# Start-up of the first retention head: the first two weight units and first two activation blocks split finer across DMA, ScalarE, VectorE and TensorE

A Trainium2 kernel in raw Bass, reviewed for correctness before it was run.

## The reference

~~~python
import jax, jax.numpy as jnp
from jax import lax
import numpy as np
D_MODEL = 2048
BATCH = 1
SEQ = 256
DEPTH = 2
PLE_DIM = 256
N_MIXERS = 2
RET_HEADS = 8
RET_QK_DIM = D_MODEL // RET_HEADS
RET_V_DIM = 2 * D_MODEL // RET_HEADS
RET_PROJ = 2 * RET_HEADS * RET_QK_DIM + 2 * RET_HEADS * RET_V_DIM
RET_CHUNK = 128
ROPE_BASE = 10000.0
POOL_WIDTH = 2 * D_MODEL
POOL_WINDOWS = (2, 4, 8, 16)
POOL_GROUPS = len(POOL_WINDOWS)
POOL_GROUP_DIM = POOL_WIDTH // POOL_GROUPS
N_RET_LAYERS = (DEPTH + 1) // 2
N_POOL_LAYERS = DEPTH // 2
NORM_EPS = 1e-6
GN_EPS = 1e-5
kernel_name = "retnet_pool_interleaved_hybrid"
def rms_norm(x, gain):
    x32 = x.astype(jnp.float32)
    y = x32 * lax.rsqrt(jnp.mean(x32 * x32, axis=-1, keepdims=True) + NORM_EPS)
    return (y * gain.astype(jnp.float32)).astype(x.dtype)
def rotate_pairs(x, cos, sin):
    xr = x.reshape(x.shape[:-1] + (x.shape[-1] // 2, 2))
    x0, x1 = xr[..., 0], xr[..., 1]
    out = jnp.stack([x0 * cos - x1 * sin, x1 * cos + x0 * sin], axis=-1)
    return out.reshape(x.shape)
def retention_branch(xn, w_in, w_out):
    b, s, _ = xn.shape
    h, dk, dv, c = RET_HEADS, RET_QK_DIM, RET_V_DIM, RET_CHUNK
    n = s // c
    f32 = jnp.float32
    q, k, v, g = jnp.split(xn @ w_in, [h * dk, 2 * h * dk, 2 * h * dk + h * dv], axis=-1)
    q = q.reshape(b, s, h, dk).astype(f32)
    k = k.reshape(b, s, h, dk).astype(f32)
    v = v.reshape(b, s, h, dv).astype(f32)
    pos = jnp.arange(s, dtype=f32)
    freq = ROPE_BASE ** (-jnp.linspace(0.0, 1.0, dk // 2, dtype=f32))
    ang = pos[:, None] * freq[None, :]
    cos = jnp.cos(ang)[None, :, None, :]
    sin = jnp.sin(ang)[None, :, None, :]
    q = rotate_pairs(q, cos, sin)
    k = rotate_pairs(k, cos, sin) * (dk ** -0.5)
    log_gamma = jnp.log1p(-(2.0 ** (-5.0 - jnp.arange(h, dtype=f32))))
    idx = jnp.arange(c, dtype=f32)
    diff = idx[:, None] - idx[None, :]
    inner_decay = jnp.where(diff[None] >= 0,
                            jnp.exp(jnp.maximum(diff, 0.0)[None] * log_gamma[:, None, None]),
                            0.0)
    q_decay = jnp.exp((idx + 1.0)[:, None] * log_gamma[None, :])
    k_decay = jnp.exp((c - 1.0 - idx)[:, None] * log_gamma[None, :])
    chunk_decay = jnp.exp(c * log_gamma)
    qc = q.reshape(b, n, c, h, dk)
    kc = k.reshape(b, n, c, h, dk)
    vc = v.reshape(b, n, c, h, dv)
    scores = jnp.einsum('bnihd,bnjhd->bnhij', qc, kc) * inner_decay
    y_inner = jnp.einsum('bnhij,bnjhv->bnihv', scores, vc)
    def step(state, inp):
        q_n, k_n, v_n = inp
        y = jnp.einsum('bihd,bhdv->bihv', q_n, state) * q_decay[None, :, :, None]
        state = state * chunk_decay[None, :, None, None] + jnp.einsum(
            'bjhd,bjhv->bhdv', k_n * k_decay[None, :, :, None], v_n)
        return state, y
    state0 = jnp.zeros((b, h, dk, dv), f32)
    _, y_cross = lax.scan(step, state0, (jnp.moveaxis(qc, 1, 0), jnp.moveaxis(kc, 1, 0),
                                         jnp.moveaxis(vc, 1, 0)))
    y = (y_inner + jnp.moveaxis(y_cross, 0, 1)).reshape(b, s, h, dv)
    mu = jnp.mean(y, axis=-1, keepdims=True)
    var = jnp.mean(jnp.square(y - mu), axis=-1, keepdims=True)
    y = ((y - mu) * lax.rsqrt(var + GN_EPS)).reshape(b, s, h * dv).astype(xn.dtype)
    return (jax.nn.silu(g) * y) @ w_out
def pool_branch(xn, w_in, w_group, scale, w_out):
    b, s, _ = xn.shape
    u, g = jnp.split(xn @ w_in, 2, axis=-1)
    u32 = u.astype(jnp.float32)
    csum = jnp.cumsum(u32, axis=1)
    t = jnp.arange(s)
    outs = []
    for gi, w in enumerate(POOL_WINDOWS):
        lo, hi = gi * POOL_GROUP_DIM, (gi + 1) * POOL_GROUP_DIM
        c_g = csum[..., lo:hi]
        c_lag = jnp.pad(c_g, ((0, 0), (w, 0), (0, 0)))[:, :s]
        cnt = jnp.minimum(t + 1, w).astype(jnp.float32)[None, :, None]
        outs.append((c_g - c_lag) / cnt - u32[..., lo:hi])
    d = jnp.stack(outs, axis=2).astype(xn.dtype)
    mixed = jnp.einsum('bsgc,gce->bsge', d, w_group).reshape(b, s, POOL_WIDTH) * scale
    return (mixed * jax.nn.silu(g)) @ w_out
def setup_inputs(seed: int = 0) -> dict:
    key = jax.random.key(seed)
    ks = jax.random.split(key, 16)
    nrm = jax.random.normal
    f32 = jnp.float32
    x = nrm(ks[0], (BATCH, SEQ, D_MODEL), f32)
    p = nrm(ks[1], (DEPTH, BATCH, SEQ, PLE_DIM), f32)
    ret_norm = 1.0 + 0.02 * nrm(ks[2], (N_RET_LAYERS, D_MODEL), f32)
    ret_w_in = nrm(ks[3], (N_RET_LAYERS, D_MODEL, RET_PROJ), f32) * D_MODEL ** -0.5
    ret_w_out = nrm(ks[4], (N_RET_LAYERS, RET_HEADS * RET_V_DIM, D_MODEL), f32) * (RET_HEADS * RET_V_DIM) ** -0.5
    pool_norm = 1.0 + 0.02 * nrm(ks[5], (N_POOL_LAYERS, D_MODEL), f32)
    pool_w_in = nrm(ks[6], (N_POOL_LAYERS, D_MODEL, 2 * POOL_WIDTH), f32) * D_MODEL ** -0.5
    pool_w_group = nrm(ks[7], (N_POOL_LAYERS, POOL_GROUPS, POOL_GROUP_DIM, POOL_GROUP_DIM), f32) * POOL_GROUP_DIM ** -0.5
    pool_scale = 1.0 + 0.1 * nrm(ks[8], (N_POOL_LAYERS, POOL_WIDTH), f32)
    pool_w_out = nrm(ks[9], (N_POOL_LAYERS, POOL_WIDTH, D_MODEL), f32) * POOL_WIDTH ** -0.5
    ple_norm = 1.0 + 0.02 * nrm(ks[10], (DEPTH, D_MODEL), f32)
    ple_w_gate = nrm(ks[11], (DEPTH, D_MODEL, D_MODEL), f32) * D_MODEL ** -0.5
    ple_w_proj = nrm(ks[12], (DEPTH, PLE_DIM, D_MODEL), f32) * PLE_DIM ** -0.5
    final_norm = 1.0 + 0.02 * nrm(ks[13], (D_MODEL,), f32)
    return {"x": x, "p": p, "ret_norm": ret_norm, "ret_w_in": ret_w_in, "ret_w_out": ret_w_out,
            "pool_norm": pool_norm, "pool_w_in": pool_w_in, "pool_w_group": pool_w_group,
            "pool_scale": pool_scale, "pool_w_out": pool_w_out, "ple_norm": ple_norm,
            "ple_w_gate": ple_w_gate, "ple_w_proj": ple_w_proj, "final_norm": final_norm}
def reference(x, p, ret_norm, ret_w_in, ret_w_out, pool_norm, pool_w_in, pool_w_group,
              pool_scale, pool_w_out, ple_norm, ple_w_gate, ple_w_proj, final_norm):
    h = x
    for i in range(DEPTH):
        j = i // N_MIXERS
        if i % N_MIXERS == 0:
            h = h + retention_branch(rms_norm(h, ret_norm[j]), ret_w_in[j], ret_w_out[j])
        else:
            h = h + pool_branch(rms_norm(h, pool_norm[j]), pool_w_in[j], pool_w_group[j],
                                pool_scale[j], pool_w_out[j])
        gate = jax.nn.sigmoid(rms_norm(h, ple_norm[i]) @ ple_w_gate[i])
        h = h + gate * (p[i] @ ple_w_proj[i])
    return rms_norm(h, final_norm)
_drawn_inputs = setup_inputs
def setup_inputs(seed=0):
    import zlib
    import numpy as np
    out = dict(_drawn_inputs(seed))
    spreads = {}
    factors = {'ret_norm': 2.847, 'pool_norm': 5.36, 'ple_norm': 50.847, 'final_norm': 7.686}
    for name, (base, spread) in spreads.items():
        noise = np.random.default_rng([zlib.crc32(name.encode()), seed]).standard_normal(out[name].shape)
        drawn = base * np.exp(spread * noise) if base else spread * noise
        out[name] = __import__('jax').numpy.asarray(drawn.astype(out[name].dtype))
    for name, factor in factors.items():
        out[name] = (out[name] * factor).astype(out[name].dtype)
    return out
~~~

## The kernel before

This version passed the check below.

Parts that the change does not touch are left out, as marked.

~~~python
from contextlib import ExitStack
import concourse.bass as bass
from concourse import mybir
F32 = mybir.dt.float32
F32R = mybir.dt.float32r
I32 = mybir.dt.int32
U16 = mybir.dt.uint16
ALU = mybir.AluOpType
ACT = mybir.ActivationFunctionType
AX = mybir.AxisListType
P = 128
D = 2048
TT = 2
SEQ = TT * P
COL = 512
NC = D // COL
KD = D // P
HEADS = 8
DK = D // HEADS
WINDOWS = (2, 4, 8, 16)
GROUPS = len(WINDOWS)
GDIM = 2 * D // GROUPS
KG = GDIM // P
KP = 2
NORM_EPS = 1e-6
GN_EPS = 1e-5
UNIT = 2
PIECE = 4
RING = 4
RAW = 4
KD_U = KD // UNIT
RO_U = COL // P // UNIT
PO_U = KG // UNIT
HEAD_U = 3 * KD_U + NC * RO_U
GROUP_U = 4 * KD_U + 2 * PO_U + NC * PO_U
EMB_U = NC
GATE_U = NC * KD_U
RET0 = 0
RET1 = 3 * KD_U
CLOSE_A = RET1 + (HEADS - 1) * HEAD_U
POOL0 = CLOSE_A + EMB_U + NC * RO_U + GATE_U
POOL1 = POOL0 + 4 * KD_U + 2 * PO_U
CLOSE_B = POOL1 + (GROUPS - 1) * GROUP_U
UNITS = CLOSE_B + EMB_U + NC * PO_U + GATE_U
PIECES = UNITS * UNIT // PIECE
STAGES = 5
MAGIC = 0x5F3759DF
NEWTON = 3
LAST = ((0, 0, COL, "C"), (1, 0, COL, "C"))
RS_STEPS = 3 + 3 * NEWTON
HEAD_STEPS = 3 + RS_STEPS
O_RET = (HEADS - 2) * NC
WARM = 18
PAD = WINDOWS[-1] // 2
WINDOW_STEPS = 5
U_FIRST = (KD_U + 3, 2 * KD_U + 3)
U_LATER = (2 * KD_U - 2, 3 * KD_U - 2)
LANDING = 7
TURNS = 2 * (HEADS - 1)
FIRST = [(p, k) for k in range(4) for p in "AC"] + [("A", k) for k in range(4, KD_U)] + [("C", k) for k in range(4, KD_U)]
FIRST_X = {FIRST.index(("A", k)): k for k in range(1, KD_U)}
# ... lines 62 to 69 left out
def trunk(nc, stream, x, xT, pT, gains, pool_scale, final_gain, rope, decay, wider, counts, ident, out):
    with ExitStack() as ctx:
        def sb(name, shape, dt):
            return ctx.enter_context(nc.sbuf_tensor(name, shape, dt))
        def sem(name):
            return ctx.enter_context(nc.semaphore(name))
# ... lines 76 to 89 left out
        LINE = 512
# ... lines 91 to 108 left out
        ARENA_KB = 48
# ... lines 110 to 124 left out
        v_lo = at("v_lo", 36, [P, TT, COL], F32R)
        xT_raw = at("xT_raw", 24, [P, KD + KD * SEQ], F32)
        gain0 = xT_raw[:, 0:KD]
        def x_cols(k0, k1):
            return slice(KD + k0 * SEQ, KD + k1 * SEQ)
        yn = at("yn", 40, [P, TT, COL], F32)
# ... lines 131 to 135 left out
        dT_hi = at("dT_hi", 8, [P, KG, SEQ], F32R)
        dT_lo = at("dT_lo", 16, [P, KG, SEQ], F32R)
        gm = at("gm", 24, [P, 2, TT, COL], F32)
        sums = [nc.alloc_sbuf_tensor_at(f"sums{i}", [P, 4, PAD + SEQ], F32,
                                        offset=arena0 + 32 * 1024 + i * 4 * (PAD + SEQ) * 4) for i in range(2)]
        d_tmp = sums[0][:, :, PAD:]
        wide = at("wide", 43, [P, GROUPS * (GROUPS - 1)], F32)
        inv = at("inv", 44, [P, GROUPS, SEQ], F32)
        fgain = at("fgain", 32, [P, D], F32)
        acc = {n: [ctx.enter_context(nc.psum_tensor(f"acc{n}{t}", [P, COL], F32)) for t in range(TT)] for n in "ABC"}
        side = [ctx.enter_context(nc.psum_tensor(f"side{b}", [P, COL], F32)) for b in range(2)]
        w_landed = [sem(f"w_landed{s}") for s in range(RAW)]
        w_first = [sem(f"w_first{b}") for b in range(UNIT)]
        xT_landed = [sem(f"xT_landed{c}") for c in range(NC + 1)]
        first_hi = sem("first_hi")
        first_lo = sem("first_lo")
        x0_hi = sem("x0_hi")
        x0_ready = sem("x0_ready")
        zero_ready = sem("zero_ready")
        gain_landed = sem("gain_landed")
        x_landed = [sem(f"x_landed{c}") for c in range(NC)]
        p_landed = sem("p_landed")
        rope_landed = sem("rope_landed")
        dec_landed = sem("dec_landed")
        idn_landed = sem("idn_landed")
# ... lines 161 to 163 left out
        stored = sem("stored")
        hi_ready = sem("hi_ready")
        lo_ready = sem("lo_ready")
        unit_used = sem("unit_used")
        p_hi = sem("p_hi")
        p_split = sem("p_split")
# ... lines 170 to 216 left out
        rs_tile = sem("rs_tile")
        fin_tile = sem("fin_tile")
        h_tile = sem("h_tile")
        dve_step = sem("dve_step")
        block = ctx.enter_context(nc.Block())
        @block.sync
        def _(sp):
            def x_chunk(c):
                sp.dma_start(h[:, :, c * COL:(c + 1) * COL],
                             x[:, c * COL:(c + 1) * COL].rearrange("(t p) d -> p t d", p=P)).then_inc(x_landed[c], 16)
            def piece(s):
                sp.dma_start(w_raw[:, s, :], stream[s, :, :]).then_inc(w_landed[s], 16)
            for b in range(UNIT):
                sp.dma_start(w_raw[:, 0, b * COL:(b + 1) * COL], stream[0, :, b * COL:(b + 1) * COL]).then_inc(w_first[b], 16)
            sp.dma_start(w_raw[:, 0, UNIT * COL:], stream[0, :, UNIT * COL:]).then_inc(w_landed[0], 16)
            def xT_part(c):
                cols = x_cols(4 * c, 4 * c + 4)
                sp.dma_start(xT_raw[:, cols], xT[:, cols]).then_inc(xT_landed[c + 1], 16)
            rounds = stream.rearrange("(i s) p n -> i s p n", s=RAW)
            def next_round(i, s):
                sp.wait_ge(lo_ready, i * (2 * RAW) + (2 * s + 2 - 2 * RAW))
                sp.dma_start(w_raw[:, s, :], rounds[i, s, :, :]).then_inc(w_landed[s], 16)
            piece(1)
            xT_part(1)
            x_chunk(0)
            piece(2)
            x_chunk(1)
# ... lines 244 to 249 left out
            next_round(1, 1)
            sp.dma_start(ropec[:], rope[0]).then_inc(rope_landed, 16)
            sp.dma_start(ropes[:], rope[1]).then_inc(rope_landed, 16)
            next_round(1, 2)
            next_round(1, 3)
            def transpose_halves():
                for t in range(TT):
                    sp.dma_start_transpose(halvesT[:, :, t * P:(t + 1) * P],
                                           halves[:, t, :, :].rearrange("p two n -> p (two n)")).then_inc(halvesT_landed, 16)
            def pieces(u0, u1, loop, n, turns):
                for q in range(u0 // 2, u1 // 2):
                    for j, u in enumerate(turns):
                        if u == 2 * q - u0:
                            sp.wait_ge(halves_ready, n + (2 * j + 2))
                            sp.sem_inc(turn_begun, 1)
                            transpose_halves()
                    next_round(loop + q // RAW, q % RAW)
# ... lines 267 to 273 left out
            pieces(CLOSE_B, UNITS, 0, 0, ())
            sp.wait_ge(out_v, 2)
            sp.wait_ge(out_a, 2)
            sp.dma_start(out[0:P, :], emb[:, 0, :]).then_inc(stored, 16)
            sp.wait_ge(out_v, 3)
            sp.wait_ge(out_a, 3)
            sp.dma_start(out[P:, 0:2 * COL], emb[:, 1, 0:2 * COL]).then_inc(stored, 16)
            sp.wait_ge(out_v, 4)
            sp.dma_start(out[P:, 3 * COL:], emb[:, 1, 3 * COL:]).then_inc(stored, 16)
            sp.wait_ge(stored, 4 * 16)
        @block.gpsimd
        def _(pool):
            pool.wait_ge(xT_landed[NC], 16)
            pool.dma_start(idn[:], ident).then_inc(idn_landed, 16)
            pool.dma_start(gain[:], gains).then_inc(gain_landed, 16)
# ... lines 289 to 298 left out
        def _(pe):
# ... lines 300 to 309 left out
            def unit(u, base, pair, hi, lo, k0, first, last, seg=0):
                pe.wait_ge(lo_ready, base + (u + 1))
                for t in range(TT):
                    mm = products(t, (seg + u) % RING, pair, hi, lo, k0, first, last)
                mm.then_inc(unit_used, 1)
            def transpose4(src, tiles):
                for j in range(4):
                    for t in range(TT):
                        mm = pe.transpose(side[j // 2][:, (j % 2) * SEQ + t * P:(j % 2) * SEQ + (t + 1) * P],
                                          src(t)[:, tiles + j * P:tiles + (j + 1) * P], idn[:])
                return mm
            def h_transposes(stage, c):
                pe.wait_ge(h_ready, NC * (stage - 1) + c + 1)
# ... lines 323 to 331 left out
            def scores(hd):
                pe.wait_ge(qkT_ready, hd + 1)
                for keys, queries, o in ((slice(0, P), slice(0, SEQ), 0), (slice(P, SEQ), slice(P, SEQ), SEQ)):
                    for j in range(2):
                        st = side[0][:, o:o + queries.stop - queries.start]
                        kh, kl = qkT_hi[:, 2 + j, keys], qkT_lo[:, 2 + j, keys]
                        qh, ql = qkT_hi[:, j, queries], qkT_lo[:, j, queries]
                        pe.matmul(st, kh, qh, start=j == 0, stop=False)
                        pe.matmul(st, kh, ql, start=False, stop=False)
                        mm = pe.matmul(st, kl, qh, start=False, stop=j == 1)
                mm.then_inc(st_done, 1)
            def values(hd):
                pe.wait_ge(pr_ready, hd + 1)
                pe.wait_ge(v_ready, hd + 1)
                for b, cols, t, a, e in ((0, slice(0, P), 0, True, True), (1, slice(P, SEQ), 0, True, False),
                                         (1, slice(SEQ, SEQ + P), 1, False, True)):
                    pe.matmul(side[b][:], pr_hi[:, cols], v_hi[:, t, :], start=a, stop=False)
                    pe.matmul(side[b][:], pr_hi[:, cols], v_lo[:, t, :], start=False, stop=False)
                    mm = pe.matmul(side[b][:], pr_lo[:, cols], v_hi[:, t, :], start=False, stop=e)
                mm.then_inc(y_done, 1)
            def first_unit():
                for b in range(UNIT):
                    wh = w_hi[:, 0, b * COL:(b + 1) * COL]
                    wl = w_lo[:, 0, b * COL:(b + 1) * COL]
                    pe.wait_ge(x0_hi, b + 1)
                    pe.wait_ge((first_hi, hi_ready)[b], 1)
                    for t in range(TT):
                        pe.matmul(acc["A"][t][:], xa_hi[:, b, t * P:(t + 1) * P], wh, start=b == 0, stop=False)
                    pe.wait_ge(x0_ready, b + 1)
                    for t in range(TT):
                        pe.matmul(acc["A"][t][:], xa_lo[:, b, t * P:(t + 1) * P], wh, start=False, stop=False)
                    pe.wait_ge((first_lo, lo_ready)[b], 1)
                    for t in range(TT):
                        mm = pe.matmul(acc["A"][t][:], xa_hi[:, b, t * P:(t + 1) * P], wl, start=False, stop=False)
                mm.then_inc(unit_used, 1)
            def first_head():
                first_unit()
                for u, (pair, k) in enumerate(FIRST):
                    if u in FIRST_X:
                        pe.wait_ge(x0_ready, (k + 1) * UNIT)
                    if u:
                        unit(u, RET0, pair, xa_hi, xa_lo, k * UNIT, k == 0, k == KD_U - 1)
                    if u == 13:
                        pe.wait_ge(idn_landed, 16)
                        qk_transposes(0)
                for k in range(KD_U):
                    unit(2 * KD_U + k, RET0, "B", xa_hi, xa_lo, k * UNIT, k == 0, k == KD_U - 1)
                    if k == 1:
                        scores(0)
                    if k == 4:
                        values(0)
            def head(hd, base):
                pe.wait_ge(qk_read, hd)
                for u in range(KD_U):
                    unit(u, base, "A", xa_hi, xa_lo, u * UNIT, u == 0, u == KD_U - 1)
                pe.wait_ge(v_ready, hd)
                for u in range(KD_U):
                    unit(KD_U + u, base, "C", xa_hi, xa_lo, u * UNIT, u == 0, u == KD_U - 1)
                pe.wait_ge(g_read, hd)
                pe.wait_ge(yT_ready, hd)
# ... lines 392 to 403 left out
                for u in range(KD_U):
                    unit(2 * KD_U + o + u, base, "B", xa_hi, xa_lo, u * UNIT, u == 0, u == KD_U - 1)
                    if u == 4:
                        values(hd)
# ... lines 408 to 461 left out
            def close(layer, base, seg, ou):
# ... lines 463 to 492 left out
                for u in range(EMB_U, last):
# ... lines 494 to 509 left out
                    for cc in range(NC):
                        if u == EMB_U + ou * (cc + 1):
                            h_transposes(2 * layer + 1, cc)
                        if cc < NC - 1 and layer == 0 and u == EMB_U + NC * ou + KD_U * (cc + 1) + 1:
                            h_transposes(2, cc)
            pe.wait_ge(zero_ready, 1)
            for _i in range(WARM):
                pe.matmul(side[0][:], junk[:, 0, 0:P], junk[:, 0, :], start=True, stop=True)
            first_head()
            with pe.Fori(1, HEADS) as hd:
# ... lines 520 to 522 left out
            with pe.Fori(1, GROUPS) as g:
                group(g, g * GROUP_U + (POOL1 - GROUP_U), False, POOL1 % RING)
            close(1, CLOSE_B, CLOSE_B % RING, PO_U)
            for i, (t, a, n, pair) in enumerate(LAST):
                for k in range(KD_U - RING, KD_U):
                    if i == 0:
                        pe.wait_ge(lo_ready, UNITS - KD_U + k + 1)
                    mm = products(t, (UNITS - KD_U + k) % RING, pair, xb_hi, xb_lo, k * UNIT, False, k == KD_U - 1, a, n)
                mm.then_inc(tile_done, 1)
        @block.scalar
        def _(act):
            def split_hi(u, base, seg, landings):
                r = (seg + u) % (2 * RAW)
                if u % 2 == 0 or (isinstance(base, int) and base + u == 1):
                    act.wait_ge(w_landed[r // 2], landings(u))
                if not (isinstance(base, int) and base + u < RING):
                    act.wait_ge(unit_used, base + (u + 1 - RING))
                act.copy(w_hi[:, r % RING, :], w_raw[:, r // 2, (r % 2) * 1024:(r % 2 + 1) * 1024]).then_inc(hi_ready, 1)
            def landed(base):
                return lambda u: ((base + u) // (2 * RAW) + 1) * 16
            def squares(stage, c):
                if stage * NC + c:
                    act.wait_ge(ssq_ready, stage * NC + c)
                if stage == 0:
                    act.wait_ge(x_landed[c], 16)
                for t in range(TT):
                    sq = act.activation(junk[:, t, :], h[:, t, c * COL:(c + 1) * COL],
                                        ACT.Square, accum_out=ssq[:, stage, t, c:c + 1])
                sq.then_inc(ssq_ready, 1)
            def stream_hi(stage, c):
                hi = xb_hi if stage % 2 else xa_hi
                act.wait_ge(hT_done, NC * (stage - 1) + c + 1)
                for j in range(4):
                    k = 4 * c + j
                    cp = act.activation(hi[:, k, :], side[j // 2][:, (j % 2) * SEQ:(j % 2 + 1) * SEQ], ACT.Copy,
                                        scale=gain[:, stage, k:k + 1])
                    if j % 2:
                        cp.then_inc(hT_hi, 1)
            def x0_hi_part(k):
                act.wait_ge(xT_landed[k // 2 if k < 4 else k // 4 + 1], 16)
                act.activation(xa_hi[:, k, :], xT_raw[:, x_cols(k, k + 1)], ACT.Copy, scale=gain0[:, k:k + 1]).then_inc(x0_hi, 1)
            def first_unit_hi():
                for b in range(UNIT):
                    x0_hi_part(b)
                    act.wait_ge(w_first[b], 16)
                    act.copy(w_hi[:, 0, b * COL:(b + 1) * COL], w_raw[:, 0, b * COL:(b + 1) * COL]
                             ).then_inc((first_hi, hi_ready)[b], 1)
            def v_hi_part(hd, done):
                act.wait_ge(unit_used, done)
                for t in range(TT):
                    act.activation(v_hi[:, t, :], acc["C"][t][:], ACT.Copy, scale=rs[:, 0, t:t + 1]).then_inc(v_hi_ready, 1)
            def pr_hi_part(hd):
                act.wait_ge(pr_whole, hd + 1)
                act.copy(pr_hi[:], pr[:]).then_inc(pr_hi_ready, 1)
            def halves_of(src):
                for t in range(TT):
                    act.copy(halves[:, t, :, :], src[:, t, :].bitcast(U16).rearrange("p (n two) -> p two n", two=2)
                             ).then_inc(halves_ready, 1)
            def words_of(n, dst):
                act.wait_ge(halvesT_landed, n * (16 * TT) + 16 * TT)
                for i in range(2):
                    act.copy(dst[:].bitcast(U16).rearrange("p k (n two) -> p two k n", two=2)[:, i, :, :],
                             halvesT[:, 4 * i:4 * i + 4, :]).then_inc(words_ready, 1)
            def qk_halves(hd):
                act.wait_ge(qk_ready, hd + 1)
                halves_of(qk)
            def qk_words(hd):
# ... lines 590 to 592 left out
                for b in range(2):
                    act.copy(qkT_hi[:, 2 * b:2 * b + 2, :], words[:, 2 * b:2 * b + 2, :]).then_inc(qkT_hi_ready, 1)
            def y_halves(hd):
                act.wait_ge(y_gated, hd + 1)
                halves_of(yn)
            def y_words(hd):
# ... lines 599 to 601 left out
                for b in range(2):
                    act.copy(oT_hi[:, 2 * b:2 * b + 2, :], words[:, 2 * b:2 * b + 2, :]).then_inc(yT_hi, 1)
            def qkT_hi_part(hd):
                act.wait_ge(qkT_done, hd + 1)
# ... lines 606 to 608 left out
            def g_sigmoid(hd, done):
                act.wait_ge(unit_used, done)
                for t in range(TT):
                    act.activation(sig[:, t, :], acc["B"][t][:], ACT.Sigmoid, scale=rs[:, 0, t:t + 1]).then_inc(sig_ready, 1)
            def y_hi_part(hd):
                act.wait_ge(yT_done, 1)
# ... lines 615 to 617 left out
            def emb_out(layer, c, base):
                act.wait_ge(unit_used, base + c + 1)
                for t in range(TT):
                    cp = act.copy(emb[:, t, c * COL:(c + 1) * COL], acc["AC"[c % 2]][t][:])
                cp.then_inc(e_read, 1)
            def z_sigmoid(layer, c, done):
                act.wait_ge(unit_used, done)
                for t in range(TT):
                    sg = act.activation(sig[:, t, :], acc["ACBC"[c]][t][:], ACT.Sigmoid,
# ... lines 627 to 631 left out
            def u_part(n, pair, done):
                act.wait_ge(unit_used, done)
                for t in range(TT):
                    cp = act.activation(u[:, t, :], acc[pair][t][:], ACT.Copy, scale=rs[:, 2, t:t + 1])
# ... lines 636 to 655 left out
            def d_hi_part(n, c):
                act.wait_ge(d_scaled, n + 1)
                for b in range(2):
                    act.copy(dT_hi[:, 4 * c + 2 * b:4 * c + 2 * b + 2, :], d_tmp[:, 2 * b:2 * b + 2, :]).then_inc(d_hi_ready, 1)
            def pg_sigmoid(n, pair, done, first):
                act.wait_ge(unit_used, done)
                if not first:
                    act.wait_ge(pg_ready, n)
                for t in range(TT):
                    act.activation(sig[:, t, :], acc[pair][t][:], ACT.Sigmoid, scale=rs[:, 2, t:t + 1]).then_inc(psig_ready, 1)
            def m_hi_part(n, k0, c):
                act.wait_ge(mT_done, n - (2 * GROUPS - 3))
                for j in range(4):
                    cp = act.activation(oT_hi[:, 4 * c + j, :], side[j // 2][:, (j % 2) * SEQ:(j % 2 + 1) * SEQ], ACT.Copy,
                                        scale=pscale[:, bass.ds(k0 + j, 1)])
                    if j % 2:
                        cp.then_inc(mT_hi, 1)
            def head(hd, base, first, landings):
                o = 0 if first else NC * RO_U
                if first:
                    first_unit_hi()
                for u in range(1 if first else 0, 3 * KD_U + o):
                    if first and u in FIRST_X:
                        for b in range(UNIT):
                            x0_hi_part(FIRST_X[u] * UNIT + b)
                    split_hi(u, base, RET1 % (2 * RAW) if not first else 0, landings)
                    if first and 7 <= u < 7 + NC:
                        squares(0, u - 7)
                    if first and u == 20:
                        act.wait_ge(p_landed, 16)
                        act.copy(pT_hi[:], p_raw).then_inc(p_hi, 1)
                    if not first and u == 2:
                        g_sigmoid(hd - 1, base)
                    if not first and u == 4:
# ... lines 690 to 704 left out
            def group(g, base, first, seg, landings):
# ... lines 706 to 709 left out
                for u in range(4 * KD_U + 2 * PO_U + o):
# ... lines 711 to 738 left out
                    if u == 4 * KD_U + o + 2:
                        pg_sigmoid(n2 + 1, "C", base + (4 * KD_U + o), False)
            def close(layer, base, ou):
                seg = base % (2 * RAW)
# ... lines 743 to 756 left out
                        if u == EMB_U + NC * ou + 4 + c:
                            finished(2 * layer * NC + c, 2 * layer + 1)
                        if u == EMB_U + ou * (c + 1) + 3:
                            stream_hi(2 * layer + 1, c)
                        z = EMB_U + NC * ou + KD_U * (c + 1)
                        if u == z + 2:
                            if c == 0:
                                act.wait_ge(rs_ready, 2 * layer + 2)
                            z_sigmoid(layer, c, base + z)
                            finished((2 * layer + 1) * NC + c, 2 * layer + 2)
                        if u == z + 4 and layer == 0:
                            stream_hi(2, c)
            act.dma_start(xT_raw[:, 0:x_cols(0, 2).stop], xT[:, 0:x_cols(0, 2).stop]).then_inc(xT_landed[0], 16)
            act.dma_start(xT_raw[:, x_cols(2, 4)], xT[:, x_cols(2, 4)]).then_inc(xT_landed[1], 16)
            act.wait_ge(xT_landed[0], 16)
            act.activation(warm[:], gain0[:, 0:1], ACT.Sigmoid)
            head(0, RET0, True, landed(0))
            with act.Fori(1, HEADS) as hd:
                head(hd, hd * HEAD_U + (RET1 - HEAD_U), False,
                     lambda u: hd * (HEAD_U // 8 * 16) + ((RET1 - HEAD_U + u) // 8 + 1) * 16)
            act.wait_ge(gain_landed, 16)
            close(0, CLOSE_A, RO_U)
            act.wait_ge(pscale_landed, 16)
            group(0, POOL0, True, POOL0 % 8, landed(POOL0))
            with act.Fori(1, GROUPS) as g:
                group(g, g * GROUP_U + (POOL1 - GROUP_U), False, POOL1 % 8,
                      lambda u: g * (GROUP_U // 8 * 16) + ((POOL1 - GROUP_U + u) // 8 + 1) * 16)
            close(1, CLOSE_B, PO_U)
            def last_sigmoid(i):
                t, a, n, pair = LAST[i]
                act.wait_ge(tile_done, i + 1)
                act.activation(sig[:, t, a:a + n], acc[pair][t][:, 0:n], ACT.Sigmoid, scale=rs[:, 3, t:t + 1]
                               ).then_inc(z_tile, 1)
            def last_squares(i):
                t, a, n, _pair = LAST[i]
                act.wait_ge(h_tile, i + 1)
                act.activation(junk[:, t, a:a + n], h[:, t, D - COL + a:D - COL + a + n], ACT.Square,
                               accum_out=ssq_end[i]).then_inc(ssq_tile, 1)
            def last_out(t, c):
# ... lines 796 to 811 left out
        def _(dve):
            own = Steps(dve, dve_step)
            def split_lo(u, base, seg):
                r = (seg + u) % (2 * RAW)
                dve.wait_ge(hi_ready, base + (u + 1))
                dve.tensor_tensor(w_lo[:, r % RING, :], w_raw[:, r // 2, (r % 2) * 1024:(r % 2 + 1) * 1024],
                                  w_hi[:, r % RING, :].bitcast(F32), ALU.subtract).then_inc(lo_ready, 1)
            def rsqrt(dst, src, scale, eps):
                w = dst.shape[-1]
# ... lines 821 to 843 left out
            def stream_lo(stage, c):
                hi, lo = (xb_hi, xb_lo) if stage % 2 else (xa_hi, xa_lo)
                for j in range(4):
                    k = 4 * c + j
                    if j % 2 == 0:
                        dve.wait_ge(hT_hi, 2 * (NC * (stage - 1) + c) + j // 2 + 1)
                    ins = dve.scalar_tensor_tensor(
                        out=lo[:, k, :], in0=side[j // 2][:, (j % 2) * SEQ:(j % 2 + 1) * SEQ],
                        scalar=gain[:, stage, k:k + 1], in1=hi[:, k, :].bitcast(F32), op0=ALU.mult, op1=ALU.subtract)
                ins.then_inc(xT_ready, 1)
            def x0_lo_part(k):
                dve.wait_ge(x0_hi, k + 1)
                dve.scalar_tensor_tensor(out=xa_lo[:, k, :], in0=xT_raw[:, x_cols(k, k + 1)], scalar=gain0[:, k:k + 1],
                                         in1=xa_hi[:, k, :].bitcast(F32), op0=ALU.mult, op1=ALU.subtract
                                         ).then_inc(x0_ready, 1)
            def first_unit_lo():
                for b in range(UNIT):
                    x0_lo_part(b)
                    dve.wait_ge((first_hi, hi_ready)[b], 1)
                    dve.tensor_tensor(w_lo[:, 0, b * COL:(b + 1) * COL], w_raw[:, 0, b * COL:(b + 1) * COL],
                                      w_hi[:, 0, b * COL:(b + 1) * COL].bitcast(F32), ALU.subtract
                                      ).then_inc((first_lo, lo_ready)[b], 1)
            def rotate(hd, done):
                dve.wait_ge(unit_used, done)
                for t in range(TT):
                    heads = acc["A"][t][:].rearrange("p (two d) -> p two d", d=DK)
                    dve.scalar_tensor_tensor(out=qk[:, t, :].rearrange("p (two d) -> p two d", d=DK), in0=heads,
                                             scalar=rs[:, 0, t:t + 1],
                                             in1=ropec[:, t, :].unsqueeze(1).to_broadcast([P, 2, DK]),
                                             op0=ALU.mult, op1=ALU.mult)
                    swapped = acc["A"][t][:].rearrange("p (h i two) -> p h i two", two=2, i=DK // 2)[:, :, :, ::-1]
                    ins = dve.scalar_tensor_tensor(
                        out=qk2[:, t, :].rearrange("p (h i two) -> p h i two", two=2, i=DK // 2), in0=swapped,
                        scalar=rs[:, 0, t:t + 1],
# ... lines 878 to 887 left out
            def pr_lo_part(hd):
                dve.wait_ge(pr_hi_ready, hd + 1)
                dve.tensor_tensor(pr_lo[:], pr[:], pr_hi[:].bitcast(F32), ALU.subtract).then_inc(pr_ready, 1)
            def qkT_lo_part(hd, first):
                for b in range(2):
                    dve.wait_ge(qkT_hi_ready, hd * 2 + (b + 1))
                    ins = dve.tensor_tensor(qkT_lo[:, 2 * b:2 * b + 2, :],
                                            side[b][:].rearrange("p (k n) -> p k n", n=SEQ) if first
                                            else words[:, 2 * b:2 * b + 2, :],
                                            qkT_hi[:, 2 * b:2 * b + 2, :].bitcast(F32), ALU.subtract)
                ins.then_inc(qkT_ready, 1)
            def v_lo_part(hd):
# ... lines 900 to 944 left out
            def window_step(g, n, i, turn):
# ... lines 946 to 963 left out
                else:
                    own.wait()
                    dve.tensor_tensor(d_tmp, d_tmp, uT[:], ALU.subtract).then_inc(d_scaled, 1)
            def d_lo_part(n, c):
                for b in range(2):
                    dve.wait_ge(d_hi_ready, n * 2 + (b + 1))
                    ks = slice(4 * c + 2 * b, 4 * c + 2 * b + 2)
                    ins = dve.tensor_tensor(dT_lo[:, ks, :], d_tmp[:, 2 * b:2 * b + 2, :], dT_hi[:, ks, :].bitcast(F32),
                                            ALU.subtract)
                ins.then_inc(d_ready, 1)
            def gate_p(n, c, pair):
                for t in range(TT):
                    dve.wait_ge(psig_ready, n * 2 + (t + 1))
                    ins = dve.scalar_tensor_tensor(out=gm[:, c, t, :], in0=acc[pair][t][:], scalar=rs[:, 2, t:t + 1],
                                                   in1=sig[:, t, :], op0=ALU.mult, op1=ALU.mult)
                ins.then_inc(pg_ready, 1)
            def mix(n, c, pair, done):
                dve.wait_ge(unit_used, done)
                for t in range(TT):
                    ins = dve.tensor_tensor(gm[:, c, t, :], acc[pair][t][:], gm[:, c, t, :], ALU.mult)
                ins.then_inc(m_ready, 1)
            def m_lo_part(n, k0, c, last=False):
                for j in range(4):
                    if j % 2 == 0:
                        dve.wait_ge(mT_hi, n * 2 + (j // 2 + 1))
                    ins = dve.scalar_tensor_tensor(
                        out=oT_lo[:, 4 * c + j, :],
                        in0=side[j // 2][:, (j % 2) * SEQ:(j % 2 + 1) * SEQ] if last else words[:, j, :],
                        scalar=pscale[:, bass.ds(k0 + j, 1)], in1=oT_hi[:, 4 * c + j, :].bitcast(F32),
                        op0=ALU.mult, op1=ALU.subtract)
                ins.then_inc(mT_ready, 1)
            def head(hd, base, first):
                o = 0 if first else NC * RO_U
                if first:
                    first_unit_lo()
                for u in range(1 if first else 0, 3 * KD_U + o):
                    if first and u in FIRST_X:
                        for b in range(UNIT):
                            x0_lo_part(FIRST_X[u] * UNIT + b)
                    split_lo(u, base, 0 if first else RET1 % (2 * RAW))
                    if first and u == 12:
                        row_scale(0)
                    if first and u == 21:
                        dve.wait_ge(p_hi, 1)
                        dve.tensor_tensor(pT_lo[:], p_raw, pT_hi[:].bitcast(F32), ALU.subtract).then_inc(p_split, 1)
                    if not first and u == 2:
                        gate_y(hd - 1)
                    if not first and u == KD_U + 3:
                        y_lo_part(hd - 1, False)
                    if u == (KD_U + 2 if not first else 14):
                        if first:
                            dve.wait_ge(rope_landed, 32)
                        rotate(hd, base + (12 if first else KD_U))
                    for c in range(NC):
                        if not first and u == 2 * KD_U + RO_U * (c + 1) + 2:
                            dve.wait_ge(unit_used, base + (2 * KD_U + RO_U * (c + 1)))
                            for t in range(TT):
                                hc = h[:, t, c * COL:(c + 1) * COL]
                                ins = dve.tensor_tensor(hc, acc["BACA"[c]][t][:], hc, ALU.add)
                            ins.then_inc(o_read, 1)
                    if u == (2 * KD_U + 4 if not first else 16):
# ... lines 1025 to 1035 left out
            def group(g, base, first, seg):
# ... lines 1037 to 1040 left out
                for u in range(4 * KD_U + 2 * PO_U + o):
# ... lines 1042 to 1053 left out
                    for c in range(NC):
                        if not first and u == 2 * KD_U + PO_U * (c + 1) + 2:
                            dve.wait_ge(unit_used, base + (2 * KD_U + PO_U * (c + 1)))
                            for t in range(TT):
                                hc = h[:, t, c * COL:(c + 1) * COL]
# ... lines 1059 to 1074 left out
            def close(layer, base, ou):
                seg = base % (2 * RAW)
                for u in range(EMB_U + NC * ou + GATE_U):
# ... lines 1078 to 1092 left out
                    for c in range(NC):
                        e = EMB_U + ou * (c + 1)
                        if u == e + 2:
                            dve.wait_ge(unit_used, base + e)
                            for t in range(TT):
                                hc = h[:, t, c * COL:(c + 1) * COL]
# ... lines 1099 to 1111 left out
            def final_gain_on(c):
# ... lines 1113 to 1115 left out
                dve.tensor_tensor(emb[:, :, c * COL:(c + 1) * COL], h[:, :, c * COL:(c + 1) * COL],
                                  fgain[:, c * COL:(c + 1) * COL].unsqueeze(1).to_broadcast([P, TT, COL]), ALU.mult
                                  ).then_inc(fin_ready, 1)
            dve.memset(junk[:, 0, :], 0.0).then_inc(zero_ready, 1)
            head(0, RET0, True)
            start = own.n
# ... lines 1122 to 1172 left out
            def last_out(t, c):
                cs = slice(c * COL, (c + 1) * COL)
                dve.tensor_scalar(emb[:, t, cs], emb[:, t, cs], rs[:, 4, t:t + 1], None, ALU.mult).then_inc(out_v, 1)
            dve.wait_ge(ssq_ready, STAGES * NC - 1)
            rest_of_row(0)
# ... lines 1178 to 1192 left out
def _tables():
# ... lines 1194 to 1207 left out
    return {
        "rope": rope.astype(f), "decay": decay.astype(f), "wider": np.tile(wider.reshape(1, -1), (P, 1)).astype(f),
        "counts": np.broadcast_to(inv[None], (P, GROUPS, SEQ)).astype(f), "ident": np.eye(P, dtype=f),
    }
def _stream(ret_in, ret_out, pool_in, pool_group, pool_out, gate_w, proj_w):
# ... lines 1213 to 1227 left out
    DV = 2 * DK
# ... lines 1229 to 1253 left out
def kernel(x, p, ret_norm, ret_w_in, ret_w_out, pool_norm, pool_w_in, pool_w_group, pool_scale, pool_w_out,
# ... lines 1255 to 1278 left out
    args = {k[3:-5]: nc.dram_tensor(k, v.shape, F32, kind="ExternalInput").ap() for k, v in arrays.items()}
    out = nc.dram_tensor("out_dram", (SEQ, D), F32, kind="ExternalOutput").ap()
# ... lines 1281 to 1284 left out
~~~

## The change

The change shortens the start of the kernel. The first weight piece arrives as four column blocks instead of two blocks and a half. The first two activation blocks arrive as two separate transfers, and VectorE makes both their high and low parts, so ScalarE is free to round weights. Units 0 and 1 are pipelined block by block through `first_units`, `first_units_hi` and `first_units_lo`. ScalarE's table warm-up reads the zeroed `junk` tile instead of waiting for data from HBM.

~~~diff
--- before.py
+++ after.py
@@ -144,9 +144,10 @@
         fgain = at("fgain", 32, [P, D], F32)
         acc = {n: [ctx.enter_context(nc.psum_tensor(f"acc{n}{t}", [P, COL], F32)) for t in range(TT)] for n in "ABC"}
         side = [ctx.enter_context(nc.psum_tensor(f"side{b}", [P, COL], F32)) for b in range(2)]
         w_landed = [sem(f"w_landed{s}") for s in range(RAW)]
-        w_first = [sem(f"w_first{b}") for b in range(UNIT)]
+        w_first = [sem(f"w_first{i}") for i in range(2 * UNIT - 1)]
+        x_first = [sem(f"x_first{b}") for b in range(UNIT)]
         xT_landed = [sem(f"xT_landed{c}") for c in range(NC + 1)]
         first_hi = sem("first_hi")
         first_lo = sem("first_lo")
         x0_hi = sem("x0_hi")
@@ -225,11 +226,11 @@
                 sp.dma_start(h[:, :, c * COL:(c + 1) * COL],
                              x[:, c * COL:(c + 1) * COL].rearrange("(t p) d -> p t d", p=P)).then_inc(x_landed[c], 16)
             def piece(s):
                 sp.dma_start(w_raw[:, s, :], stream[s, :, :]).then_inc(w_landed[s], 16)
-            for b in range(UNIT):
-                sp.dma_start(w_raw[:, 0, b * COL:(b + 1) * COL], stream[0, :, b * COL:(b + 1) * COL]).then_inc(w_first[b], 16)
-            sp.dma_start(w_raw[:, 0, UNIT * COL:], stream[0, :, UNIT * COL:]).then_inc(w_landed[0], 16)
+            for i in range(PIECE):
+                sp.dma_start(w_raw[:, 0, i * COL:(i + 1) * COL], stream[0, :, i * COL:(i + 1) * COL]
+                             ).then_inc(w_landed[0] if i == PIECE - 1 else w_first[i], 16)
             def xT_part(c):
                 cols = x_cols(4 * c, 4 * c + 4)
                 sp.dma_start(xT_raw[:, cols], xT[:, cols]).then_inc(xT_landed[c + 1], 16)
             rounds = stream.rearrange("(i s) p n -> i s p n", s=RAW)
@@ -348,29 +349,30 @@
                     pe.matmul(side[b][:], pr_hi[:, cols], v_hi[:, t, :], start=a, stop=False)
                     pe.matmul(side[b][:], pr_hi[:, cols], v_lo[:, t, :], start=False, stop=False)
                     mm = pe.matmul(side[b][:], pr_lo[:, cols], v_hi[:, t, :], start=False, stop=e)
                 mm.then_inc(y_done, 1)
-            def first_unit():
-                for b in range(UNIT):
-                    wh = w_hi[:, 0, b * COL:(b + 1) * COL]
-                    wl = w_lo[:, 0, b * COL:(b + 1) * COL]
-                    pe.wait_ge(x0_hi, b + 1)
-                    pe.wait_ge((first_hi, hi_ready)[b], 1)
-                    for t in range(TT):
-                        pe.matmul(acc["A"][t][:], xa_hi[:, b, t * P:(t + 1) * P], wh, start=b == 0, stop=False)
-                    pe.wait_ge(x0_ready, b + 1)
-                    for t in range(TT):
-                        pe.matmul(acc["A"][t][:], xa_lo[:, b, t * P:(t + 1) * P], wh, start=False, stop=False)
-                    pe.wait_ge((first_lo, lo_ready)[b], 1)
-                    for t in range(TT):
-                        mm = pe.matmul(acc["A"][t][:], xa_hi[:, b, t * P:(t + 1) * P], wl, start=False, stop=False)
-                mm.then_inc(unit_used, 1)
+            def first_units():
+                for u in range(2):
+                    for b in range(UNIT):
+                        wh = w_hi[:, u, b * COL:(b + 1) * COL]
+                        wl = w_lo[:, u, b * COL:(b + 1) * COL]
+                        pe.wait_ge(x0_hi, b + 1)
+                        pe.wait_ge((first_hi, hi_ready)[b], u + 1)
+                        for t in range(TT):
+                            pe.matmul(acc["AC"[u]][t][:], xa_hi[:, b, t * P:(t + 1) * P], wh, start=b == 0, stop=False)
+                        pe.wait_ge(x0_ready, b + 1)
+                        for t in range(TT):
+                            pe.matmul(acc["AC"[u]][t][:], xa_lo[:, b, t * P:(t + 1) * P], wh, start=False, stop=False)
+                        pe.wait_ge((first_lo, lo_ready)[b], u + 1)
+                        for t in range(TT):
+                            mm = pe.matmul(acc["AC"[u]][t][:], xa_hi[:, b, t * P:(t + 1) * P], wl, start=False, stop=False)
+                    mm.then_inc(unit_used, 1)
             def first_head():
-                first_unit()
+                first_units()
                 for u, (pair, k) in enumerate(FIRST):
                     if u in FIRST_X:
                         pe.wait_ge(x0_ready, (k + 1) * UNIT)
-                    if u:
+                    if u > 1:
                         unit(u, RET0, pair, xa_hi, xa_lo, k * UNIT, k == 0, k == KD_U - 1)
                     if u == 13:
                         pe.wait_ge(idn_landed, 16)
                         qk_transposes(0)
@@ -532,9 +534,9 @@
         @block.scalar
         def _(act):
             def split_hi(u, base, seg, landings):
                 r = (seg + u) % (2 * RAW)
-                if u % 2 == 0 or (isinstance(base, int) and base + u == 1):
+                if u % 2 == 0:
                     act.wait_ge(w_landed[r // 2], landings(u))
                 if not (isinstance(base, int) and base + u < RING):
                     act.wait_ge(unit_used, base + (u + 1 - RING))
                 act.copy(w_hi[:, r % RING, :], w_raw[:, r // 2, (r % 2) * 1024:(r % 2 + 1) * 1024]).then_inc(hi_ready, 1)
@@ -558,16 +560,17 @@
                                         scale=gain[:, stage, k:k + 1])
                     if j % 2:
                         cp.then_inc(hT_hi, 1)
             def x0_hi_part(k):
-                act.wait_ge(xT_landed[k // 2 if k < 4 else k // 4 + 1], 16)
+                act.wait_ge(xT_landed[1 if k < 4 else k // 4 + 1], 16)
                 act.activation(xa_hi[:, k, :], xT_raw[:, x_cols(k, k + 1)], ACT.Copy, scale=gain0[:, k:k + 1]).then_inc(x0_hi, 1)
-            def first_unit_hi():
-                for b in range(UNIT):
-                    x0_hi_part(b)
-                    act.wait_ge(w_first[b], 16)
-                    act.copy(w_hi[:, 0, b * COL:(b + 1) * COL], w_raw[:, 0, b * COL:(b + 1) * COL]
-                             ).then_inc((first_hi, hi_ready)[b], 1)
+            def first_units_hi():
+                for u in range(2):
+                    for b in range(UNIT):
+                        i = u * UNIT + b
+                        act.wait_ge(w_landed[0] if i == PIECE - 1 else w_first[i], 16)
+                        act.copy(w_hi[:, u, b * COL:(b + 1) * COL], w_raw[:, 0, i * COL:(i + 1) * COL]
+                                 ).then_inc((first_hi, hi_ready)[b], 1)
             def v_hi_part(hd, done):
                 act.wait_ge(unit_used, done)
                 for t in range(TT):
                     act.activation(v_hi[:, t, :], acc["C"][t][:], ACT.Copy, scale=rs[:, 0, t:t + 1]).then_inc(v_hi_ready, 1)
@@ -672,10 +675,10 @@
                         cp.then_inc(mT_hi, 1)
             def head(hd, base, first, landings):
                 o = 0 if first else NC * RO_U
                 if first:
-                    first_unit_hi()
-                for u in range(1 if first else 0, 3 * KD_U + o):
+                    first_units_hi()
+                for u in range(2 if first else 0, 3 * KD_U + o):
                     if first and u in FIRST_X:
                         for b in range(UNIT):
                             x0_hi_part(FIRST_X[u] * UNIT + b)
                     split_hi(u, base, RET1 % (2 * RAW) if not first else 0, landings)
@@ -765,12 +768,13 @@
                             z_sigmoid(layer, c, base + z)
                             finished((2 * layer + 1) * NC + c, 2 * layer + 2)
                         if u == z + 4 and layer == 0:
                             stream_hi(2, c)
-            act.dma_start(xT_raw[:, 0:x_cols(0, 2).stop], xT[:, 0:x_cols(0, 2).stop]).then_inc(xT_landed[0], 16)
+            act.dma_start(xT_raw[:, 0:x_cols(0, 1).stop], xT[:, 0:x_cols(0, 1).stop]).then_inc(x_first[0], 16)
+            act.dma_start(xT_raw[:, x_cols(1, 2)], xT[:, x_cols(1, 2)]).then_inc(x_first[1], 16)
             act.dma_start(xT_raw[:, x_cols(2, 4)], xT[:, x_cols(2, 4)]).then_inc(xT_landed[1], 16)
-            act.wait_ge(xT_landed[0], 16)
-            act.activation(warm[:], gain0[:, 0:1], ACT.Sigmoid)
+            act.wait_ge(zero_ready, 1)
+            act.activation(warm[:], junk[:, 0, 0:1], ACT.Sigmoid)
             head(0, RET0, True, landed(0))
             with act.Fori(1, HEADS) as hd:
                 head(hd, hd * HEAD_U + (RET1 - HEAD_U), False,
                      lambda u: hd * (HEAD_U // 8 * 16) + ((RET1 - HEAD_U + u) // 8 + 1) * 16)
@@ -855,15 +859,21 @@
                 dve.wait_ge(x0_hi, k + 1)
                 dve.scalar_tensor_tensor(out=xa_lo[:, k, :], in0=xT_raw[:, x_cols(k, k + 1)], scalar=gain0[:, k:k + 1],
                                          in1=xa_hi[:, k, :].bitcast(F32), op0=ALU.mult, op1=ALU.subtract
                                          ).then_inc(x0_ready, 1)
-            def first_unit_lo():
-                for b in range(UNIT):
-                    x0_lo_part(b)
-                    dve.wait_ge((first_hi, hi_ready)[b], 1)
-                    dve.tensor_tensor(w_lo[:, 0, b * COL:(b + 1) * COL], w_raw[:, 0, b * COL:(b + 1) * COL],
-                                      w_hi[:, 0, b * COL:(b + 1) * COL].bitcast(F32), ALU.subtract
-                                      ).then_inc((first_lo, lo_ready)[b], 1)
+            def first_units_lo():
+                for u in range(2):
+                    for b in range(UNIT):
+                        if u == 0:
+                            dve.wait_ge(x_first[b], 16)
+                            dve.tensor_scalar(xa_hi[:, b, :], xT_raw[:, x_cols(b, b + 1)], gain0[:, b:b + 1], None, ALU.mult
+                                              ).then_inc(x0_hi, 1)
+                            x0_lo_part(b)
+                        i = u * UNIT + b
+                        dve.wait_ge((first_hi, hi_ready)[b], u + 1)
+                        dve.tensor_tensor(w_lo[:, u, b * COL:(b + 1) * COL], w_raw[:, 0, i * COL:(i + 1) * COL],
+                                          w_hi[:, u, b * COL:(b + 1) * COL].bitcast(F32), ALU.subtract
+                                          ).then_inc((first_lo, lo_ready)[b], 1)
             def rotate(hd, done):
                 dve.wait_ge(unit_used, done)
                 for t in range(TT):
                     heads = acc["A"][t][:].rearrange("p (two d) -> p two d", d=DK)
@@ -994,10 +1004,10 @@
                 ins.then_inc(mT_ready, 1)
             def head(hd, base, first):
                 o = 0 if first else NC * RO_U
                 if first:
-                    first_unit_lo()
-                for u in range(1 if first else 0, 3 * KD_U + o):
+                    first_units_lo()
+                for u in range(2 if first else 0, 3 * KD_U + o):
                     if first and u in FIRST_X:
                         for b in range(UNIT):
                             x0_lo_part(FIRST_X[u] * UNIT + b)
                     split_lo(u, base, 0 if first else RET1 % (2 * RAW))
~~~

## The check

The check is the build for the chip, then a run in the instruction-level simulator with its race detector on. The run must end, and the outputs must be finite and agree with the reference within bounds. The ways it can end:

A. it passes
B. a data race: two accesses to the same memory (SBUF, PSUM or DRAM) that nothing orders, a PSUM bank conflict among them
C. a semaphore race: a wait that different increments can meet, or an increment or clear that is not ordered with a wait and can change what the wait sees
D. deadlock or hang: instructions wait on each other for ever, whether the build finds the cycle, the simulator stops, or the run times out
E. NaN or inf turns up in an output or on the way
F. wrong values: finite, but they differ from the reference by more than the check allows
G. a read of memory that was never written or still holds another tile's data, or an access out of bounds
H. the build refuses the kernel: no space, an operand or instruction that the hardware rules do not allow, or a check of the builder such as low-precision accumulation
I. the chip stops the program with an error

## The review, before the run

**Weight blocks, safe.** Four DMAs fill disjoint columns of `w_raw[:, 0, :]` and signal `w_first[0..2]` and `w_landed[0]`. ScalarE waits on the matching one through `w_landed[0] if i == PIECE - 1 else w_first[i]`. `w_landed[0]` still receives 16 for round 0, so `landed(u)` is unchanged for later rounds.

**Weight counters, safe.** `first_hi` and `hi_ready` each step 1, 2 over the two units, and so do `first_lo` and `lo_ready`. Both loops then resume at u = 2 with `hi_ready` = `lo_ready` = 2, as `split_lo` and `unit` expect. Refilling slot 0 in round 1 waits for `lo_ready >= 2`, which follows the last read of piece 0.

**The dropped `base + u == 1` case in `split_hi`, safe.** Unit 1 no longer goes through it.

**PE, safe in shape.** Units 0 and 1 use `acc["A"]` and `acc["C"]`, with `start` at b == 0. `unit_used` reaches 2, and PE resumes at `u > 1`. `w_hi` slots 0 and 1 are not reused until `unit_used` allows it.

**Warm-up, safe.** `junk[:, 0, 0:1]` is read after `zero_ready`. `xT_landed[0]` is left with no user, and three semaphores are added.

**Numerics, safe.** The multiply into `xa_hi` moves to VectorE. The low part is still product minus high part, so the split still closes.

**Least trusted: `gain0` on ScalarE.** `gain0` is `xT_raw[:, 0:KD]`. It is delivered only by the first DMA, which now signals `x_first[0]`.
- Before, ScalarE waited on `xT_landed[0]` ahead of the warm-up, and that covered every later gain read.
- Now only VectorE waits, in `dve.wait_ge(x_first[b], 16)`.
- At u = 2, `FIRST_X` sends ScalarE into `x0_hi_part(2)`, which reads `scale=gain0[:, k:k + 1]` after waiting only on `xT_landed[1]`. That semaphore belongs to a different DMA, for blocks 2 and 3.
- ScalarE's other waits so far are `zero_ready`, which VectorE raises before it looks at `x_first`, and the weight semaphores. `unit_used` is not waited on until unit 4.
- So no chain leads from `x_first[0]` to this read. Sharing the ACT queue does not help: the Trainium skill's DMA page says completion is not FIFO per issuing engine. The gain read is unordered with the DMA write.

**Second doubtful place: `x0_hi`.** VectorE now raises it for blocks 0 and 1, and ScalarE for blocks 2 and up.
- ScalarE's increment for block 2 depends only on `xT_landed[1]` and the weight blocks. Nothing places it after VectorE's two increments.
- PE's `pe.wait_ge(x0_hi, b + 1)` at 1 or 2, and VectorE's own wait in `x0_lo_part`, can therefore be met by ScalarE's increments while `xa_hi[:, 0]` or `xa_hi[:, 1]` is unwritten.
- Waits at 3 and above on VectorE come after its two increments in its own program.

**Which comes first.** In the likely timing the data lands in time. VectorE's second increment comes after one weight subtraction, while ScalarE still has weight copies to do. Wrong values are therefore unlikely, and the race detector decides. ScalarE's activation for block 2 reads `gain0` when it runs and raises `x0_hi` only when it completes, so the unordered read should be reported before the mixed counter. If the detector treated one DMA queue as ordered, the counter would remain as the fault.

No wait lacks its increments, so a hang is unlikely.

Chances: A 0.10, B 0.47, C 0.36, D 0.02, E 0.01, F 0.01, G 0.02, H 0.01, I 0.00.

Forecast: B

## The result

The version failed with a semaphore race.

~~~text
SemaphoreRace: Activation (I-4486) increments semaphore 116:x0_hi from 2 to 3 and is not ordered after DVE (I-5815)'s wait for it >= 1, which can be met by DVE (I-5813) (incremented it to 1) and also by this update: on hardware the wait may pass after either.
~~~

## The repair

A later version passed the same check. Against the failing version:

~~~diff
--- before.py
+++ after.py
@@ -556,18 +556,20 @@
                 act.wait_ge(hT_done, NC * (stage - 1) + c + 1)
                 for j in range(4):
                     k = 4 * c + j
                     cp = act.activation(hi[:, k, :], side[j // 2][:, (j % 2) * SEQ:(j % 2 + 1) * SEQ], ACT.Copy,
                                         scale=gain[:, stage, k:k + 1])
                     if j % 2:
                         cp.then_inc(hT_hi, 1)
             def x0_hi_part(k):
                 act.wait_ge(xT_landed[1 if k < 4 else k // 4 + 1], 16)
+                if k == UNIT:
+                    act.wait_ge(x0_ready, UNIT)
                 act.activation(xa_hi[:, k, :], xT_raw[:, x_cols(k, k + 1)], ACT.Copy, scale=gain0[:, k:k + 1]).then_inc(x0_hi, 1)
             def first_units_hi():
                 for u in range(2):
                     for b in range(UNIT):
                         i = u * UNIT + b
                         act.wait_ge(w_landed[0] if i == PIECE - 1 else w_first[i], 16)
                         act.copy(w_hi[:, u, b * COL:(b + 1) * COL], w_raw[:, 0, i * COL:(i + 1) * COL]
                                  ).then_inc((first_hi, hi_ready)[b], 1)
             def v_hi_part(hd, done):
~~~

## Why

**The fault.** Two engines now count on one semaphore. In the old version every increment of `x0_hi` came from ScalarE's `x0_hi_part`, blocks 0, 1, 2 and on, so program order on one engine fixed which block each value stood for. After the change VectorE raises it for blocks 0 and 1:

`dve.tensor_scalar(xa_hi[:, b, :], ... ).then_inc(x0_hi, 1)`

ScalarE raises it for blocks 2 and up through `x0_hi_part`. A wait for the values 1 or 2 is meant to stand for blocks 0 and 1, but the counter cannot tell who raised it.

**Nothing ordered ScalarE's first increment.** `FIRST` begins (A,0), (C,0), (A,1), so `FIRST_X` holds u = 2 with k = 1. At u = 2 ScalarE calls `x0_hi_part(2)`. Its waits until then are `zero_ready`, which VectorE raises before its first block, the four weight semaphores, and `xT_landed[1]`. `unit_used` is first waited on at u = 4, because of `base + u < RING`. No chain leads from VectorE's work on blocks 0 and 1 to that increment.

**Reading the message.** I-5813 brings the count to 1, so it is VectorE's `tensor_scalar` for b = 0. I-5815 waits for at least 1, which VectorE does only in `x0_lo_part(0)`, by `dve.wait_ge(x0_hi, k + 1)`. I-4486 takes the count from 2 to 3. That fits ScalarE's block 2 after both VectorE increments. On that reading the simulated order was the intended one; the detector objects that ScalarE's increment could have come first and met the wait. TensorE's `pe.wait_ge(x0_hi, b + 1)` in `first_units` had the same weakness, though the message does not name it.

**The repair.** Its only two new lines are in `x0_hi_part`:

`if k == UNIT:`
`act.wait_ge(x0_ready, UNIT)`

Only VectorE raises `x0_ready`, once per `x0_lo_part`. A value of 2 means the low parts of blocks 0 and 1 are finished, hence both VectorE increments of `x0_hi` and both of its waits are past. ScalarE's increments can then only take the counter to 3 and beyond. TensorE's waits for 1 and 2 may still run later, but both blocks are written before any ScalarE increment exists. One wait at block 2 is enough, since later blocks follow in ScalarE's program.

This cures the fault rather than silencing the check. It makes no cycle: up to the end of `x0_lo_part(1)` VectorE needs from outside its own program only `x_first` and the first weight block, which ScalarE has rounded earlier in `first_units_hi`.

The same wait also orders ScalarE's reads of `gain0` after `x_first[0]`, because VectorE waited for that semaphore first.

**What is not settled.** The printed report does not name the `gain0` read. No run of a version with separate counters but without that order is shown.

## On a chip

It could do harm: if ScalarE's block 2 finished early, TensorE could pass a wait and multiply an `xa_hi` block not yet written, and VectorE could subtract before its own product had landed, giving silently wrong sums. This rests on the code and on the Trainium skill's VectorE page, which says a same-engine read after write is not safe without a semaphore; no chip run is shown.

## The review in hindsight

The review found the cause but chose another letter. Its second doubtful place says that ScalarE's block 2 is not placed after VectorE's two increments, and that TensorE's wait and "VectorE's own wait in `x0_lo_part`" can be met by ScalarE. The VectorE wait is the one the tool's message names.

The step that went wrong is "the unordered read should be reported before the mixed counter". It assumed that the `gain0` read was unordered, quoting that completion is "not FIFO per issuing engine" without working out the engine counts. The DMA page's example is a later DMA on one engine after an earlier one on sixteen. Here both transfers span the 128 partitions of `xT_raw`, so by that page both use 16 engines, and each engine's semaphore write lands only after its earlier writes. On that reading `xT_landed[1]` at 16 also covers the earlier transfer on the ScalarE queue.

The review named this escape itself ("If the detector treated one DMA queue as ordered, the counter would remain as the fault") but gave it less weight. The counter race needed no assumption about DMA at all: the two engines' `then_inc(x0_hi, 1)` lines show it, together with the lack of any ScalarE wait on VectorE's blocks 0 and 1 before block 2.

## What to carry to other kernels

When part of a job moves to another engine, list every increment of its semaphore again. If two engines now raise one counter and low waits stand for the first engine's share, each increment of the second must be ordered after that share or after those waits, or the low waits can be met by the wrong event; one wait on a later signal of the first engine was enough here. Before calling a read unordered behind two DMAs of one queue, work out how many DMA engines each transfer uses; in the kernel itself, still order the read after the semaphore of the transfer that brings the data.
